# A change to a kernel

A Trainium2 kernel in Tile. Each change is traced through the code before it is run; then its result is given, and at the end why.

## The inputs

From the reference program:

~~~python
D_MODEL = 2048
BATCH = 1
SEQ = 512
DEPTH = 1
ATTN_HEADS = 8
ATTN_HEAD_DIM = 128
ATTN_WIDTH = ATTN_HEADS * ATTN_HEAD_DIM
Q_BLOCK = 128
SSM_WIDTH = D_MODEL // 4
SSM_GROUP = 16
SSM_GROUPS = SSM_WIDTH // SSM_GROUP
SSM_STATE = 64
DT_MIN = 1e-3
DT_MAX = 1e-1
N_BRANCHES = 2
PEER_HEADS = 8
PEER_N_KEYS = 128
PEER_N_EXPERTS = PEER_N_KEYS * PEER_N_KEYS
PEER_QUERY_DIM = 256
PEER_HALF_DIM = PEER_QUERY_DIM // 2
PEER_TOPK = 16
PEER_CHUNK = 128
N_MOD = 6
RMS_EPS = 1e-6
NEG_INF = -1e30
IN_SIZES = (ATTN_WIDTH, ATTN_WIDTH, ATTN_WIDTH, ATTN_HEADS, SSM_WIDTH, D_MODEL, D_MODEL)
IN_WIDTH = sum(IN_SIZES)
IN_SPLIT_POINTS = tuple(int(v) for v in np.cumsum(IN_SIZES)[:-1])
kernel_name = "hybrid_s5_fox_peer_block"
~~~

The reference program's inputs, by name, type and shape:

~~~text
x: float32 [1, 512, 2048]
c: float32 [1, 2048]
w_ada: float32 [1, 2048, 12288]
b_ada: float32 [1, 12288]
norm1_w: float32 [1, 2048]
w_in: float32 [1, 2048, 7688]
b_forget: float32 [1, 8]
q_norm_w: float32 [1, 128]
k_norm_w: float32 [1, 128]
ssm_A_re: float32 [1, 32, 64]
ssm_A_im: float32 [1, 32, 64]
ssm_log_dt: float32 [1, 32]
ssm_B_re: float32 [1, 32, 64, 16]
ssm_B_im: float32 [1, 32, 64, 16]
ssm_C_re: float32 [1, 32, 16, 64]
ssm_C_im: float32 [1, 32, 16, 64]
ssm_D: float32 [1, 32, 16]
w_glu: float32 [1, 512, 512]
b_glu: float32 [1, 512]
w_ssm_up: float32 [1, 512, 2048]
w_attn_up: float32 [1, 1024, 2048]
w_out: float32 [1, 2048, 2048]
norm2_w: float32 [1, 2048]
w_peer_q: float32 [1, 2048, 2048]
peer_sub_keys: float32 [1, 8, 2, 128, 128]
peer_u: float32 [1, 16384, 2048]
peer_v: float32 [1, 16384, 2048]
~~~

## The kernel

This version passes the check below. Parts that the changes do not touch are left out, as marked.

~~~python
from contextlib import ExitStack
import concourse.bass as bass
import concourse.tile as tile
from concourse import mybir
from concourse.masks import make_identity
F32 = mybir.dt.float32
F32R = mybir.dt.float32r
I32 = mybir.dt.int32
U32 = mybir.dt.uint32
BF = mybir.dt.bfloat16
AF = mybir.ActivationFunctionType
ALU = mybir.AluOpType
PSUM = bass.MemoryType.PSUM
DRAM = bass.MemoryType.DRAM
P = 128
S = 512
D = 2048
KT = D // P
NH = 8
TT = S // P
EPS = 1e-6
NEG = -1e30
TM = S - P
NX = 32
TS = P + NX
TD = S - TS
REP = P // NX if NX else 0
NSX = NX
XS = 0.8
XV = 0.4
PV = 5
GH = 7
VB = 3
LN = 3
VF = 3
LG = 8
WP = 7
XP = 5
TODO = ('', 't', 't', 'g', 't', 'g', 't', 'g')
PE_ROWS = (2, 3, 5, 6, 7, 12)
NA = 3
XT = 5
WT = (0, 1)
NT = 4
W3 = 0
WV = ()
ST = 1
S0 = 75
RS = (0, 1, 3, 4, 5, 6, 7)
SH = (0,) * 8 + (2,) * 8
TW = -(-TD // 32) * 32
CH = [(c, min(P, TD - c)) for c in range(0, TD, P)]
PI = 3.14159265358979
TWO_PI_HI = 6.28125
TWO_PI_MID = 0.0019350051879882812
TWO_PI_LO = 3.0199159819567e-07
MAGIC = 12582912.0
class Builder:
    def __init__(self, ctx, tc, a, out, dbg=None, stop=None):
        self.ctx, self.tc, self.nc, self.a, self.out = ctx, tc, tc.nc, a, out
        self.dbg = dbg or {}
        self.stop = stop
        self.uid = 0
        self.early = []
        self.bg = []
    def pool(self, es, name, bufs=1, space=None, side=None, **kw):
        k = dict(name=name, bufs=bufs, **kw)
        if space is not None:
            k["space"] = space
        if side is not None:
            k["side"] = side
        return es.enter_context(self.tc.tile_pool(**k))
    def t(self, pool, shape, dt=F32, tag=None, bufs=None):
        self.uid += 1
        k = {}
        if bufs is not None:
            k["bufs"] = bufs
        return pool.tile(list(shape), dt, tag=tag, name=f"{tag}_{self.uid}", **k)
    def dump(self, name, ap):
        if name in self.dbg:
            dst, f = self.dbg[name]
            self.nc.sync.dma_start(f(dst), ap)
    def mm3(self, ps, lhi, llo, rhi, rlo, start, stop):
        mm = self.nc.tensor.matmul
        mm(ps, lhi, rhi, start=start, stop=False)
        mm(ps, lhi, rlo, start=False, stop=False)
        mm(ps, llo, rhi, start=False, stop=stop)
    def split(self, hi, lo, src, lo_eng=None):
        nc = self.nc
        nc.scalar.copy(hi, src)
        return (lo_eng or nc.vector).tensor_sub(lo, src, hi.bitcast(F32))
    def wload(self, w2d, k0, nk, c0, cols, perm=None):
        nc = self.nc
        wf = self.t(self.wpool, [P, nk, cols], F32, "wf")
        if perm == "cols":
            n = cols // 4
            for k in range(nk):
                nc.sync.dma_start(wf[:, k].rearrange("p (g c) -> p g c", g=4),
                                  w2d[(k0 + k) * P:(k0 + k + 1) * P].rearrange("p (g c) -> p g c", g=4)
                                  [:, :, c0:c0 + n])
        else:
            nc.sync.dma_start(wf, w2d[k0 * P:(k0 + nk) * P, c0:c0 + cols].rearrange("(k p) c -> p k c", p=P))
        return wf
    def wunit(self, w2d, k0, nk, c0, cols, perm=None):
        with self.tc.high_priority(4000):
            wf = self.early.pop(0) if self.early else self.wload(w2d, k0, nk, c0, cols, perm)
            hi = self.t(self.wpool, [P, nk, cols], F32R, "whi", bufs=2)
            lo = self.t(self.wpool, [P, nk, cols], F32R, "wlo", bufs=2)
            if perm == "cols":
                for k in range(nk):
                    a, b = (w[:, k].rearrange("p (n g c) -> p n g c", g=4, c=32) for w in (hi, lo))
                    self.split(a, b, wf[:, k].rearrange("p (g n c) -> p n g c", g=4, c=32))
            else:
                self.split(hi, lo, wf)
        return hi, lo
    def background(self, *gens):
        self.bg.extend(gens)
    def tick(self):
        for b in self.bg:
            b[2] += b[1]
            while b[2] >= 1 and b[0]:
                b[2] -= 1
                try:
                    next(b[0][0])
                except StopIteration:
                    b[0].pop(0)
                    b[2] += 1
    def flush(self, b):
        while b[0]:
            for _ in b[0].pop(0):
                pass
    def proj(self, w2d, nk, c0, cols, act, pool, tag):
        nn = cols // P
        ps = [self.t(pool, [P, S], F32, tag) for _ in range(nn)]
        for k0 in range(0, nk, 4):
            hi, lo = self.wunit(w2d, k0, 4, c0, cols)
            for n in range(nn):
                for k in range(4):
                    ah, al = act(k0 + k)
                    c = slice(n * P, (n + 1) * P)
                    self.mm3(ps[n], hi[:, k, c], lo[:, k, c], ah, al, k0 + k == 0, k0 + k == nk - 1)
            self.tick()
        return ps
    def proj_tok(self, w2d, nk, c0, act, pool, tag):
        mm = self.nc.tensor.matmul
        ps = [self.t(pool, [P, 2, 256], F32, tag) for _ in range(2)]
        for k0 in range(0, nk, 4):
            hi, lo = self.wunit(w2d, k0, 4, c0, 256)
            for t in range(TT):
                o = ps[t // 2][:, t % 2, :]
                for k in range(4):
# ... lines 152 to 155 left out
                    mm(o, al, hi[:, k, :], start=False, stop=kk == nk - 1, skip_group_check=True)
            self.tick()
        return ps
    def exp_small(self, pool, x, shape, tag):
        V = self.nc.vector
# ... lines 161 to 165 left out
        V.tensor_scalar(n, x, 1.4426950408889634, None, op0=ALU.mult)
        yield
        V.tensor_scalar(n, n, MAGIC, None, op0=ALU.add)
        yield
        V.tensor_scalar(n, n, MAGIC, None, op0=ALU.subtract)
# ... lines 171 to 182 left out
        V.tensor_scalar(n, n, 127.0, None, op0=ALU.add)
# ... lines 184 to 186 left out
        V.tensor_scalar(e, e, 23, None, op0=ALU.arith_shift_left)
# ... lines 188 to 190 left out
    def rsqrt(self, r, v, tmp):
        nc = self.nc
        nc.scalar.activation(r, v, AF.Sqrt)
        nc.vector.reciprocal(r, r)
        nc.vector.tensor_mul(tmp, r, r)
        nc.vector.tensor_mul(tmp, tmp, v)
        nc.vector.tensor_scalar(tmp, tmp, -0.5, 1.5, op0=ALU.mult, op1=ALU.add)
        nc.vector.tensor_mul(r, r, tmp)
# ... lines 199 to 236 left out
    def ada(self, m, q, pool, bufs=None, tag="adaw"):
# ... lines 238 to 253 left out
    def mcol(self, m, k):
        return self.modc[:, m * KT + k:m * KT + k + 1]
    def pcol(self, m, k):
        return self.modp[:, (m - 2) * KT + k:(m - 2) * KT + k + 1]
    def permute(self, pool, m0, n):
# ... lines 259 to 262 left out
        rows = self.t(pool, [r, P], F32, "pmr", bufs=1)
        nc.scalar.copy(rows, tp[0:r])
        nc.sync.dma_start(self.md[m0 - 2:m0 - 2 + n].rearrange("m (k c) -> (m k) c", c=P), rows)
        back = self.t(pool, [r, 4, 32], F32, "pmb", bufs=1)
# ... lines 267 to 272 left out
    def start(self, es, w_u, then):
        nc, V, G = self.nc, self.nc.vector, self.nc.gpsimd
# ... lines 275 to 281 left out
        for q in range(4):
            for n in range(KT):
# ... lines 284 to 286 left out
                if q and n in WT:
                    seq.append(("w", q - 1, WT.index(n)))
        at = len(seq) - W3
        seq[at:at] = [("w", 3, c) for c in range(2)]
        tiles = {}
        free = [(ap, "adaw", NA)] * NA + [(self.wpool, "wf", None)] * 3
        def load():
            while seq and (free or seq[0][0] == "x"):
                key = seq.pop(0)
                if key[0] == "x":
                    t = self.t(xp, [P, D], F32, "xt", bufs=TT)
# ... lines 298 to 313 left out
        def take(*key):
            t, slot = tiles.pop(key)
            free.append(slot)
            return t
# ... lines 318 to 393 left out
        def share(q, ws):
            for n in range(4):
                hi, lo = ws[n // 2]
                cc = slice(n % 2 * P, (n % 2 + 1) * P)
                for k in range(4):
                    kk = 4 * q + k
                    ah, al = self.h[kk]
                    self.mm3(ups[n], hi[:, k, cc], lo[:, k, cc], ah, al, kk == 0, kk == KT - 1)
                    yield
        first = self.s5_loads()
        load()
        s5 = self.s5_setup(first)
        for _ in range(S0):
# ... lines 407 to 444 left out
        for _ in pend:
            pass
        for _ in s5:
# ... lines 448 to 470 left out
    def s5_setup(self, loads):
        nc, a, cp = self.nc, self.a, self.cpool
        J = 16
# ... lines 474 to 488 left out
        def nt(tag):
            return self.t(self.s5w, [P, J], F32, tag)
# ... lines 491 to 634 left out
    def s5_tile(self, m, jj, bt, u):
# ... lines 636 to 643 left out
        def v(x):
            return x.rearrange("p (c t) -> p c t", c=4)
        V = nc.vector
# ... lines 647 to 674 left out
        def v(x):
            return x.rearrange("p (c t) -> p c t", c=4)
# ... lines 677 to 747 left out
    def v_tok(self, pss):
        out = []
        for b in range(2):
            v = self.t(self.apool, [P, 2, 256], F32, "a")
            self.nc.scalar.copy(v, pss[b])
            out.append(v)
        return out
# ... lines 755 to 764 left out
        def score(t):
            n = (t + 1) * P
            q0 = slice(t * P, n)
            sm = self.t(ap, [P, 2], F32, "sm", bufs=4)
            ps = self.t(self.ptp, [P, S], F32, "tp")
            nc.tensor.matmul(ps[:, 0:n], q[:, q0], k[:, 0:n], start=True, stop=True)
            s = ss[t] = self.t(ap, [P, S], F32, "S", bufs=3)
            nc.vector.scalar_tensor_tensor(s[:, 0:n], ps[:, 0:n], self.cq[:, t, h:h + 1], ncum[:, 0:n],
                                           op0=ALU.add, op1=ALU.add)
            nc.vector.tensor_add(s[:, q0], s[:, q0], self.mask)
            nc.vector.tensor_reduce(sm[:, 0:1], s[:, 0:n], op=ALU.max, axis=mybir.AxisListType.X, negate=True)
            nc.scalar.activation(s[:, 0:n], s[:, 0:n], AF.Exp, bias=sm[:, 0:1], accum_out=sm[:, 1:2])
            nc.vector.reciprocal(sm[:, 1:2], sm[:, 1:2])
            nc.scalar.activation(s[:, 0:n], s[:, 0:n], AF.Copy, scale=sm[:, 1:2])
        def trans(t):
            n = (t + 1) * P
            s = ss.pop(t)
            pt = self.t(self.ptp, [P, S], F32, "tp")
            for j in range(t + 1):
                nc.tensor.transpose(pt[:, j * P:(j + 1) * P], s[:, j * P:(j + 1) * P], self.ident)
            pT = pts[t] = self.t(ap, [P, S], F32, "PT", bufs=2)
            nc.scalar.copy(pT[:, 0:n], pt[:, 0:n])
        def value(t):
            pT = pts.pop(t)
            po = self.t(self.ptp, [P, P], F32, "tp")
            c = slice((h % 2) * P, (h % 2) * P + P)
            for j in range(t + 1):
                nc.tensor.matmul(po, v[j // 2][:, j % 2, c], pT[:, j * P:(j + 1) * P], start=j == 0, stop=j == t)
            nc.scalar.copy(y[:, t * P:(t + 1) * P], po)
# ... lines 794 to 805 left out
        gs = []
# ... lines 807 to 824 left out
    def gates(self, jp, pool, tag):
        nc, w = self.nc, self.a["w_in"][0]
        r = []
        for base in (3592, 5640):
            ps = self.proj(w, KT, base + jp * 256, 256, lambda k: self.h[k], self.pmm, "mm")
            for i in range(2):
                sg = self.t(pool, [P, S], F32, tag)
                nc.scalar.activation(sg, ps[i], AF.Sigmoid)
                r.append(sg)
        return r
    def merge(self, jp, sg, ys, ya):
        nc = self.nc
        pu = self.proj(self.a["w_ssm_up"][0], 4, jp * 256, 256, lambda k: ys[k], self.pmx, "mx")
        for i in range(2):
            nc.vector.tensor_mul(sg[i], sg[i], pu[i])
        pa = self.proj(self.a["w_attn_up"][0], 8, jp * 256, 256, lambda k: ya[k], self.pmx, "mx")
        for i in range(2):
            nc.vector.tensor_mul(sg[2 + i], sg[2 + i], pa[i])
            m = self.t(self.apool, [P, S], F32, "a")
            nc.gpsimd.tensor_add(m, sg[i], sg[2 + i])
            self.dump(f"mg{jp * 2 + i}", m)
            self.mg.append(m)
    def wout(self, es):
# ... lines 848 to 858 left out
        def load(q):
            xl = self.t(rp, [P, 16, P], F32, "xl", bufs=2)
            for g in (0, 2, 1, 3):
                nc.sync.dma_start(xl[g * 32:(g + 1) * 32], x2t[g, :, :, q * P:(q + 1) * P])
            xls.append(xl)
        load(0)
        for q in range(4):
# ... lines 866 to 875 left out
            for i in range(4):
# ... lines 877 to 881 left out
                if n == 0:
                    nc.scalar.activation(self.sacc, x2, AF.Square)
                elif n == KT - 1:
                    self.slast = self.t(self.n2p, [P, S], F32, "dg")
                    nc.scalar.activation(self.slast, x2, AF.Square)
# ... lines 887 to 895 left out
    def rows(self, row, src, n, e):
# ... lines 897 to 902 left out
        for gi, m in ((0, P), (1, NX)):
            if m:
                nc.scalar.copy(row[0:m, gi, :, k4 * 32:k4 * 32 + 32], tp[0:m, gi].rearrange("p (g c) -> p g c", g=4))
        if k4 == 3:
            for gi, m in ((0, P), (1, NX)):
# ... lines 908 to 910 left out
    def norm2(self, hss):
        nc, rp = self.nc, self.n2p
        ps = self.t(self.ptp, [P, TT], F32, "tp")
        for t in range(TT):
            for i, sq in enumerate((self.sacc, self.slast)):
                nc.tensor.matmul(ps[:, t:t + 1], sq[:, t * P:(t + 1) * P], self.ones[:, 0:1], start=i == 0, stop=i == 1)
        ms, rs, tm = (self.t(rp, [P, TT], F32, f"n2{x}") for x in range(3))
        nc.vector.tensor_scalar(ms, ps, 1.0 / D, EPS, op0=ALU.mult, op1=ALU.add)
        self.rsqrt(rs, ms, tm)
        dg = self.t(rp, [P, S], F32, "dg").rearrange("p (t c) -> p t c", t=TT)
        for t in range(TT):
            nc.vector.tensor_scalar(dg[:, t], self.ident, rs[:, t:t + 1], None, op0=ALU.mult)
        rb = self.t(self.pA, [P, S], F32, "A", bufs=2)
        for t in range(TT):
            nc.tensor.matmul(rb[:, t * P:(t + 1) * P], self.ones, dg[:, t], start=True, stop=True)
        a2 = self.t(rp, [P, KT], F32, "a2")
        nc.vector.scalar_tensor_tensor(a2, self.modp[:, 2 * KT:3 * KT], 1.0, self.col1[:, 112:128],
                                       op0=ALU.add, op1=ALU.mult)
        self.h2 = []
        self.h2s = []
        yield
        hfs = []
        def scaled(k):
            if k < KT:
                hf = self.t(rp, [P, S], F32, "hf", bufs=3)
                nc.vector.scalar_tensor_tensor(hf, self.x2[k], a2[:, k:k + 1], rb, op0=ALU.mult, op1=ALU.mult)
                hfs.append(hf)
        scaled(0)
        for k in range(KT):
            scaled(k + 1)
            hf, sh = hfs.pop(0), self.pcol(3, k)
            for pool, c, dst in ((self.h2p, slice(P, S), self.h2), (self.h2sp, slice(0, P), self.h2s)):
                n = c.stop - c.start
                hi, lo = self.t(pool, [P, n], F32R, "hi", bufs=KT), self.t(pool, [P, n], F32R, "lo", bufs=KT)
                nc.scalar.activation(hi, hf[:, c], AF.Identity, bias=sh)
                nc.vector.scalar_tensor_tensor(lo, hf[:, c], sh, hi.bitcast(F32), op0=ALU.add, op1=ALU.subtract)
                dst.append((hi, lo))
            hs = self.t(rp, [P, TS], F32, "hs", bufs=4)
            nc.gpsimd.tensor_scalar(hs, hf[:, 0:TS], 1.0, sh, op0=ALU.mult, op1=ALU.add)
            hss.append(hs)
            yield
    def norm2_rows(self, hss):
        for k in range(KT):
            if k % 4 == 0:
                row = self.t(self.n2p, [P, 2, 4, P], F32, "row", bufs=1)
            self.rows(row, hss.pop(0), k, 0)
            yield
    def top16(self, l, pool, n):
        V = self.nc.vector
        for v, i, src in l:
            V.max(out=v[:, 0:8], in_=src)
        for v, i, src in l:
            V.max_index(i[:, 0:8], v[:, 0:8], src)
        ws = [self.t(pool, [P, n], F32, "tk", bufs=2) for _ in l]
        for w, (v, i, src) in zip(ws, l):
            V.match_replace(out=w, in_to_replace=v[:, 0:8], in_values=src, imm_value=-3.0e38)
        for w, (v, i, src) in zip(ws, l):
            V.max(out=v[:, 8:16], in_=w)
        for w, (v, i, src) in zip(ws, l):
            V.max_index(i[:, 8:16], v[:, 8:16], w)
    def routes(self, es, norm, rows, opened, early):
        nc, V, G = self.nc, self.nc.vector, self.nc.gpsimd
        pq = self.pool(es, "pq", 1, PSUM)
        w2 = self.a["w_peer_q"][0]
        mm = nc.tensor.matmul
        wfs, ws, todo = {}, {}, []
        NU = NH * 4
        def load(u):
            if u < NU:
                wfs[u] = self.t(self.wpool, [P, 4, 256], F32, "wf")
                for g in (0, 2, 1, 3):
                    r0, c0 = g * S + u % 4 * P, u // 4 * 256
                    nc.sync.dma_start(wfs[u][g * 32:(g + 1) * 32],
                                      w2[r0:r0 + P, c0:c0 + 256].rearrange("(k p) c -> p k c", p=32))
        def split(u):
            if u < NU:
                hi = self.t(self.wpool, [P, 4, 256], F32R, "whi", bufs=2)
                lo = self.t(self.wpool, [P, 4, 256], F32R, "wlo", bufs=2)
                self.split(hi, lo, wfs.pop(u), G)
                ws[u] = hi, lo
                load(u + 3)
        def tick():
            while todo:
                try:
                    next(todo[0])
                    return
                except StopIteration:
                    todo.pop(0)
        self.skn = []
        def keys(h):
            if h < NH:
                skn = self.t(self.h2sp, [P, 2, P], F32, "skn", bufs=2)
                nc.sync.dma_start(skn, self.a["peer_sub_keys"][0][h].rearrange("t n d -> n t d"))
                self.skn.append(skn)
# ... lines 1005 to 1008 left out
        for _ in range(LN):
            next(norm)
        for h in range(NH):
            pd = [self.t(pq, [P, TM], F32, "pd", bufs=3) for n in range(2)]
            pss = self.t(pq, [P, 256], F32, "ps", bufs=1)
            for j in range(4):
                hi, lo = ws.pop(4 * h + j)
                split(4 * h + j + 1)
                if j == 3:
# ... lines 1018 to 1020 left out
                def dense(n, k):
                    kk = 4 * j + k
                    c = slice(n * P, (n + 1) * P)
                    a, b = self.h2[kk]
                    self.mm3(pd[n], hi[:, k, c], lo[:, k, c], a, b, kk == 0, kk == KT - 1)
                def first(k):
                    kk = 4 * j + k
                    a, b = self.h2s[kk]
                    mm(pss, a, hi[:, k], start=kk == 0, stop=False)
                    mm(pss, a, lo[:, k], start=False, stop=False)
                    mm(pss, b, hi[:, k], start=False, stop=kk == KT - 1)
                if h == 0:
                    for k in range(4):
                        for n in range(2):
                            dense(n, k)
                        first(k)
                        next(norm, None)
                        next(rows)
                    continue
                for n in range(2):
                    for k in range(4):
                        dense(n, k)
                    tick()
                for k in range(4):
                    first(k)
                tick()
            if h == 0:
                ep = opened()
                rt = self.rt = [self.t(self.rtp, [P, TT, NH, 16], F32, f"rt{x}") for x in range(3)]
                iota = self.t(ep, [P, 16], F32, "io16")
                G.iota(iota, pattern=[[1, 16]], base=0, channel_multiplier=0, allow_small_or_imprecise_dtypes=True)
            qs = self.t(ep, [P, 2, P], F32, "qs", bufs=2)
            qt = self.t(ep, [P, 2, S], F32, "qt", bufs=2)
            for i in range(2):
                nc.scalar.copy(qt[:, i, P:S], pd[i])
            nc.scalar.copy(qs.rearrange("p t d -> p (t d)"), pss)
            todo.append(self.choose(h, ep, qs, qt, iota))
        return (x for g in todo for x in g)
    def choose(self, h, ep, qs, qt, iota):
        nc, V, G = self.nc, self.nc.vector, self.nc.gpsimd
        mm = nc.tensor.matmul
        rt = self.rt
        skn = self.skn.pop(0)
        yield
        tp = self.t(self.ptp, [P, 2, 2, P], F32, "tp")
        for i in range(2):
            nc.tensor.transpose(tp[:, 0, i], qs[:, i], self.ident)
        for i in range(2):
            nc.tensor.transpose(tp[:, 1, i], skn[:, i], self.ident)
        skt = self.t(ep, [P, 2, P], F32, "skt", bufs=2)
        nc.scalar.copy(qt[:, :, 0:P], tp[:, 0])
        nc.scalar.copy(skt, tp[:, 1])
        yield
        sv = self.t(ep, [P, TT, 2, 16], F32, "sv", bufs=2)
        si = self.t(ep, [P, TT, 2, 16], U32, "si", bufs=2)
        scs = []
        for i in range(2):
            pc = self.t(self.ptp, [P, TT, P], F32, "tp")
            for t in range(TT):
                mm(pc[:, t], qt[:, i, t * P:(t + 1) * P], skt[:, i], start=True, stop=True)
            sc = self.t(ep, [P, TT, P], F32, "sc", bufs=2)
            nc.scalar.copy(sc, pc)
            scs.append(sc)
        yield
        for i in range(2):
            for t in range(0, TT, 2):
                self.top16([(sv[:, t + e, i], si[:, t + e, i], scs[i][:, t + e]) for e in range(2)], ep, P)
                yield
        tv = self.t(ep, [P, TT, 16], F32, "tv", bufs=2)
        ti = self.t(ep, [P, TT, 16], U32, "ti", bufs=2)
        for t in range(0, TT, 2):
            l = []
            for e in range(t, t + 2):
                cd = self.t(ep, [P, 16, 16], F32, "cd", bufs=2)
                V.tensor_tensor(cd, sv[:, e, 0, :, None].to_broadcast([P, 16, 16]),
                                sv[:, e, 1, None, :].to_broadcast([P, 16, 16]), op=ALU.add)
                l.append((tv[:, e], ti[:, e], cd.rearrange("p a b -> p (a b)")))
            yield
            self.top16(l, ep, 256)
            yield
        w = rt[2][:, :, h, :]
        sm = self.t(ep, [P, TT, 1], F32, "smx", bufs=2)
        tv2 = self.t(ep, [P, TT, 16], F32, "tv2", bufs=2)
        V.tensor_sub(tv2, tv, tv[:, :, 0:1].to_broadcast([P, TT, 16]))
        sf = self.t(ep, [P, TT, 2, 16], F32, "sf", bufs=2)
        V.tensor_copy(sf, si)
        es = []
        for i in range(2):
            u = self.t(ep, [P, TT, 16], U32, "ru", bufs=2)
            V.tensor_scalar(u, ti, 4 if i == 0 else 15, None,
                            op0=ALU.logical_shift_right if i == 0 else ALU.bitwise_and)
            f = self.t(ep, [P, TT, 16], F32, "rf", bufs=2)
            V.tensor_copy(f, u)
            eq = self.t(ep, [P, TT * 16, 16], F32, "eq", bufs=2)
            V.tensor_tensor(eq, f.rearrange("p t s -> p (t s)")[:, :, None].to_broadcast([P, TT * 16, 16]),
                            iota[:, None, :].to_broadcast([P, TT * 16, 16]), op=ALU.is_equal)
            e4 = eq.rearrange("p (t s) r -> p t s r", t=TT)
            G.tensor_mul(e4, e4, sf[:, :, i, None, :].to_broadcast([P, TT, 16, 16]))
            es.append(e4)
        yield
        nc.scalar.activation(tv2, tv2, AF.Exp)
        yield
        for i in range(2):
            V.tensor_reduce(rt[i][:, :, h, :], es[i], op=ALU.add, axis=mybir.AxisListType.X)
        V.tensor_reduce(sm, tv2, op=ALU.add, axis=mybir.AxisListType.X)
        V.reciprocal(sm, sm)
        V.tensor_mul(w, tv2, sm.to_broadcast([P, TT, 16]))
    def spread(self, es, rt):
        nc, V, G = self.nc, self.nc.vector, self.nc.gpsimd
        sp = self.pool(es, "spread", side="right")
        iota = self.t(sp, [P, P], F32, "io")
        if TW > TD:
            G.memset(iota, 0.0)
            for r in range(0, TW - TD, 4):
                n = min(4, TW - TD - r)
                nc.sync.dma_start(self.wd[:, :, TD + r:TD + r + n],
                                  iota[:, None, 0:n * 32].to_broadcast([P, 4, n * 32]).rearrange(
                                      "p g (t c) -> p g t c", c=32))
        G.iota(iota, pattern=[[1, P]], base=0, channel_multiplier=0, allow_small_or_imprecise_dtypes=True)
        f2 = [r.rearrange("p t h s -> p t (h s)") for r in rt]
        cols = []
        for i in range(3):
            tp = self.t(self.ptp, [P, TM], F32, "tp")
            for t in range(1, TT):
                nc.tensor.transpose(tp[:, (t - 1) * P:t * P], f2[i][:, t], self.ident)
            c = self.t(sp, [P, TD], F32, f"col{i}")
            nc.scalar.copy(c, tp[:, NX:TM])
            cols.append(c)
        V.scalar_tensor_tensor(self.idf, f2[0][:, 0:2], 128.0, f2[1][:, 0:2], op0=ALU.mult, op1=ALU.add)
# ... lines 1150 to 1156 left out
        B = 4
        io = iota[:, None, :].to_broadcast([P, B, P])
        NG = TD // B
        built = []
        ev = None
        def col(i, n):
            return cols[i][:, n * B:(n + 1) * B, None].to_broadcast([P, B, P])
        for n in range(NG + 2):
# ... lines 1165 to 1183 left out
            if n >= 2:
                la, rb = built.pop(0)
                e = (n - 2) % 2
                ps = self.t(self.pep, [P, B, P], F32, "V", bufs=4)
                if e == 0:
                    ev = self.t(sp, [P, 4, 2 * B, 32], F32, "ev", bufs=2)
                for q in range(B):
                    nc.tensor.matmul(ps[:, q], la[:, q], rb[:, q], start=True, stop=True)
                nc.scalar.copy(ev[:, :, e * B:(e + 1) * B].rearrange("p g q c -> p q g c"),
                               ps.rearrange("p q (g c) -> p q g c", g=4))
                if e:
# ... lines 1195 to 1197 left out
    def gathered(self, gp):
        nc, V, G = self.nc, self.nc.vector, self.nc.gpsimd
        u, v = self.a["peer_u"][0], self.a["peer_v"][0]
        NS = NH * 16
        groups = [(NS, self.ids, self.rt[2][:, 0].rearrange("p h s -> p (h s)"))]
        if NX:
            groups.append((NSX, self.idxi, self.idx[:, 1]))
        todo = []
        for gi, (n, ids, _) in enumerate(groups):
            todo += [(src, ids, s) for src in (u, v) for s in range(n)] + [(None, gi, 0)]
        q = []
        def ahead():
            if todo:
                src, ids, s = todo.pop(0)
                g = self.t(gp, [P, D], F32, "g", bufs=3)
                if src is None:
                    nc.sync.dma_start(g[0:NX if ids else P], self.hx[P if ids else 0:TS if ids else P, 1])
                else:
                    G.indirect_dma_start(out=g, out_offset=None, in_=src,
                                         in_offset=bass.IndirectOffsetOnAxis(ap=ids[:, s:s + 1], axis=0))
                q.append(g)
        used = [0]
        def ahead_g():
            while used[0]:
                used[0] -= 1
                ahead()
        self.ahead_g = ahead_g
        def rows(e, gi):
            t = self.t(gp, [P, D], F32, "big", bufs=1)
            if gi == 0:
                nc.sync.dma_start(t, self.hx[0:P, e])
            else:
                for r in range(REP):
                    nc.sync.dma_start(t[r * NX:(r + 1) * NX], self.hx[P:TS, e])
            return t
        hr = rows(0, 0)
        for _ in range(3):
            ahead()
        yield
        for gi, (n, _, w) in enumerate(groups):
# ... lines 1238 to 1242 left out
            for s in range(n):
                g = q.pop(0)
                V.scalar_tensor_tensor(g, g, 1.0, hr, op0=ALU.mult, op1=ALU.mult, accum_out=av[:, s:s + 1])
                used[0] += 1
                yield
            nc.scalar.activation(av, av, AF.Gelu)
            yield
            V.tensor_mul(av, av, w)
            acc = self.t(gp, [P, D], F32, "big", bufs=1)
            for s in range(n):
                g = q.pop(0)
                if s == 0:
                    V.tensor_scalar(acc, g, av[:, 0:1], None, op0=ALU.mult)
# ... lines 1256 to 1260 left out
            if gi:
                rsum = self.t(gp, [P, NX], F32, "rsum")
                V.tensor_copy(rsum, self.ident[:, 0:NX])
                for r in range(1, REP):
                    V.tensor_add(rsum, rsum, self.ident[:, r * NX:(r + 1) * NX])
            x2 = q.pop(0)
            for c4 in range(4):
                c = slice(c4 * S, (c4 + 1) * S)
# ... lines 1269 to 1289 left out
    def experts(self, route):
        nc, V, G = self.nc, self.nc.vector, self.nc.gpsimd
        E = 128
        ND0 = self.nd0
        up = self.up
        with ExitStack() as es:
# ... lines 1296 to 1299 left out
            def load_u(i):
                if i < E:
                    t = ufs[i] = self.t(up, [P, 4, S], F32, "uf", bufs=2)
                    for g in (0, 2, 1, 3):
                        nc.sync.dma_start(t[g * 32:(g + 1) * 32], u[i, g])
            def load_v(n):
                if n >= 2 * E - 8:
                    n = {0: 0, 2: 2, 4: 4, 6: 6}.get(n - 2 * E + 8)
                    if n is not None:
                        t = self.t(up, [P, 4, S], F32, "uf", bufs=2)
                        nc.sync.dma_start(t, v2[E // 4 - 1, :, :, n * 256:(n + 2) * 256])
                        for i in range(2):
                            vfs[2 * E - 8 + n + i] = t[:, :, i * 256:(i + 1) * 256]
                else:
                    t = vfs[n] = self.t(vp, [P, 4, 256], F32, "vf", bufs=VF)
                    nc.sync.dma_start(t, v2[n // 8, :, :, (n % 8) * 256:(n % 8 + 1) * 256])
            def split_v(n):
                if n < 4 * E:
                    vhi = self.t(vp, [P, 4, P], F32R, "vhi", bufs=VB)
                    vlo = self.t(vp, [P, 4, P], F32R, "vlo", bufs=VB)
                    self.split(vhi, vlo, vfs[n // 2][:, :, n % 2 * P:n % 2 * P + P], G)
                    vsp[n] = vhi, vlo
                    if n % 2:
                        vfs.pop(n // 2)
                        load_v(n // 2 + VF)
            def trans_u(i, c):
                ut = self.t(up, [P, 4, P], F32, "ut", bufs=2)
                V.transpose(ut.rearrange("p k (b e) -> p k b e", e=32),
                            ufs[i][:, :, c * P:(c + 1) * P].rearrange("p b (k e) -> p k b e", e=32))
                hi = self.t(up, [P, 4, P], F32R, "uhi", bufs=5)
                lo = self.t(up, [P, 4, P], F32R, "ulo", bufs=5)
                self.split(hi, lo, ut, V if c % 2 == 0 and i >= ND0 else G)
                if c == 3:
                    ufs.pop(i)
                    load_u(i + 2)
                return hi, lo
            def score(i, c, hl):
                for k in range(4):
                    kk = 4 * c + k
                    a, b = (x[:, NX:TM] for x in self.h2[kk])
                    self.mm3(pas[i], hl[0][:, k], hl[1][:, k], a, b, kk == 0, kk == KT - 1)
            def gelu(i, f=AF.Gelu):
                ga = self.t(up, [P, TD], F32, "ga", bufs=4)
                nc.scalar.activation(ga, pas.pop(i), f)
                return ga
            pas = {}
            def scores(i, cur, mid):
                nxt = []
                pas[i] = self.t(self.pA, [P, TD], F32, "A", bufs=2)
                for c in range(4):
                    score(i, c, cur[c])
                    if i + 1 < E:
                        nxt.append(trans_u(i + 1, c))
                    mid(c)
                return gelu(i, AF.Copy), nxt
            wts = {}
            def load_w(i):
                if i < E:
                    wt = wts[i] = self.t(vp, [P, TW], F32, "wt", bufs=3)
                    nc.sync.dma_start(wt, self.wd[i].rearrange("g (t j) c -> (g t) (j c)", t=32))
            def times(ga, i):
                pw = self.t(vp, [P, TW], F32, "wT", bufs=1)
                V.transpose(pw.rearrange("p (t j) -> p j t", t=32), wts.pop(i).rearrange("p (j c) -> p j c", c=32))
                V.tensor_mul(ga, ga, pw[:, 0:TD])
                load_w(i + 3)
            def halves(ga):
                ghi = self.t(ep, [P, TD], F32R, "ghi", bufs=GH)
                glo = self.t(ep, [P, TD], F32R, "glo", bufs=7)
                self.split(ghi, glo, ga)
                return ghi, glo
            def value(quad, gs, dt):
                vhi, vlo = vsp.pop(16 * quad + dt)
                po = self.t(self.pep, [P, TD], F32, "V", bufs=4)
                for e in range(4):
                    self.mm3(po, vhi[:, e], vlo[:, e], gs[e][0], gs[e][1], e == 0, e == 3)
                if quad == 0:
                    nc.scalar.copy(acc[:, dt], po)
                else:
                    V.tensor_add(acc[:, dt], acc[:, dt], po)
                split_v(16 * quad + dt + VB)
            nxt = []
            def early(j):
                if j < 2:
                    load_u(j)
                else:
                    for c in (0, 1) if j == 2 else (2, 3):
                        nxt.append(trans_u(0, c))
            rest = route(early)
            n = 0
            def deferred(tick):
                nonlocal n, nxt
                ga, nxt = scores(n, nxt, lambda c: tick())
                nc.sync.dma_start(self.gd[n], ga)
                n += 1
            def last():
                next(rest, None)
            while n < self.prep:
                deferred(last)
            for _ in rest:
                pass
            self.end_routes()
            self.pep = self.pool(es, "pep", 1, PSUM)
            gat = self.gathered(self.pool(es, "gath", side="right"))
            def step(*_):
                next(gat, None)
            vp = self.pool(es, "exv")
            for i in range(VF):
                load_v(i)
            with ExitStack() as ds:
                spread = self.spread(ds, self.rt)
                deferred(lambda: None)
                next(spread)
                left, k = TD // 4 + 2, 4 * (ND0 - 3 - n)
                credit = 0.0
                def mid():
                    nonlocal credit, k
                    credit += left / k
                    while credit > 0.5:
                        credit -= 1
                        next(spread, None)
                    self.ahead_g and self.ahead_g()
                self.ahead_g = None
                while n < ND0 - 3:
                    deferred(mid)
                    step()
                for _ in spread:
                    pass
            ep = self.pool(es, "ex")
            acc = self.t(ep, [P, KT, TD], F32, "acc")
            for i in range(3):
                load_w(i)
            gas = []
            def load_ga(i):
                if i < ND0:
                    ga = self.t(up, [P, TD], F32, "ga", bufs=4)
                    nc.sync.dma_start(ga, self.gd[i])
                    gas.append(ga)
            load_ga(0)
            while n < ND0:
                deferred(self.ahead_g)
                step()
            for i in range(VB):
                split_v(i)
            if True:
                for i in range(1, 3):
                    load_ga(i)
                prev, gs = [], []
                extra = 0.0
                for i in range(E):
                    full = i >= ND0
                    extra += XS if full else XV
                    more = extra >= 1
                    extra -= more
                    if full:
                        pas[i] = self.t(self.pA, [P, TD], F32, "A", bufs=2)
                        cur, nxt = nxt, []
                        todo = dict(enumerate(TODO))
                        if not more:
                            todo[XP] = ""
                    else:
                        todo = {5: "g", 7: "g" if more else ""}
                    for p in range(0 if full else 4, 8):
                        if not full and p == PV:
                            ga = gas.pop(0)
                            nc.scalar.activation(ga, ga, AF.Gelu)
                            times(ga, i)
                            load_ga(i + 3)
                        if p < 4:
                            score(i, p, cur[p])
                            if p == 3:
                                ga = gelu(i)
                        elif i >= 4:
                            value(i // 4 - 1, prev, 4 * (i % 4) + p - 4)
                        self.ahead_g()
                        if full and p == WP:
                            times(ga, i)
                        w = todo.get(p, "") if i >= 4 else ""
                        if i < 4:
                            w = ""
                        for x in w:
                            if x == "g" and (i < E - 1 or p < LG):
                                step()
                            elif x == "t" and i + 1 < E:
                                nxt.append(trans_u(i + 1, len(nxt)))
                    gs.append(halves(ga))
                    if i % 4 == 3:
                        prev, gs = gs, []
                xs = []
                def load_x(dt):
                    if dt < KT:
                        x = self.t(up, [P, S], F32, "uhi", bufs=5)
                        src = self.x2d[dt // 4, 4 * (dt % 4):4 * (dt % 4) + 4]
                        nc.sync.dma_start(x[:, 0:TD], src.rearrange("k c t -> (k c) t"))
                        xs.append(x)
                def finish(q):
                    for t, (c, n) in enumerate(CH):
                        ps = self.t(self.ptp, [P, 4, P], F32, "tp")
                        for d in range(4):
                            nc.tensor.transpose(ps[0:n, d], acc[:, 4 * q + d, c:c + n], self.ident)
                        o = self.t(up, [P, S], F32, "ulo", bufs=5)
                        nc.scalar.copy(o[0:n], ps[0:n].rearrange("p d c -> p (d c)"))
                        nc.sync.dma_start(self.out[0, TS + c:TS + c + n, q * S:(q + 1) * S], o[0:n])
                for dt in range(4):
                    load_x(dt)
                for dt in range(KT):
                    value(E // 4 - 1, prev, dt)
                    V.scalar_tensor_tensor(acc[:, dt], acc[:, dt], self.mcol(5, dt), xs.pop(0)[:, 0:TD],
                                           op0=ALU.mult, op1=ALU.add)
                    load_x(dt + 4)
                    self.ahead_g()
                    step()
                    if dt % 4 == 1 and dt > 4:
                        finish(dt // 4 - 1)
                for _ in gat:
                    self.ahead_g()
                finish(3)
    def build(self):
# ... lines 1517 to 1520 left out
        self.yd = [self.t(self.dram, [P, S], F32, f"yd{h}") for h in range(NH)]
        self.x2d = self.t(self.dram, [4, KT, 32, TD], F32, "x2d")
        self.md = self.t(self.dram, [3, D], F32, "md")
        self.nd0 = 24
        self.gd = [self.t(self.dram, [P, TD], F32, f"gd{i}") for i in range(self.nd0)]
        self.hx = self.t(self.dram, [TS, 2, D], F32, "hx")
        self.wd = self.t(self.dram, [P, 4, TW, 32], F32, "wd")
# ... lines 1528 to 1607 left out
        self.ids = self.t(self.rtp, [P, P], I32, "ids")
        if NX:
            self.idx = self.t(self.rtp, [P, 2, NSX], F32, "idx")
            self.idxi = self.t(self.rtp, [P, NSX], I32, "idxi")
        self.h2p = self.pool(left, "h2d")
        self.up = self.pool(left, "up")
        e1 = ctx.enter_context(ExitStack())
        self.h2sp = self.pool(e1, "h2s")
        pmx.close()
        ppm.close()
        self.pA = self.pool(ctx, "pA", 1, PSUM)
        def opened():
            n2.close()
            apool.close()
            return self.pool(e1, "ep")
        def end_routes():
            e1.close()
            right.close()
        self.end_routes = end_routes
        hss = []
        norm = self.norm2(hss)
        self.prep = 6
        with tc.manual_schedule():
            self.experts(lambda early: self.routes(e1, norm, self.norm2_rows(hss), opened, early))
def make(tc, args, out, dbg=None, stop=None):
    with ExitStack() as ctx:
        Builder(ctx, tc, args, out, dbg, stop).build()
_INS = ["x", "c", "w_ada", "b_ada", "norm1_w", "w_in", "b_forget", "q_norm_w", "k_norm_w",
        "ssm_A_re", "ssm_A_im", "ssm_log_dt", "ssm_B_re", "ssm_B_im", "ssm_C_re", "ssm_C_im", "ssm_D",
        "w_glu", "b_glu", "w_ssm_up", "w_attn_up", "w_out", "norm2_w", "w_peer_q", "peer_sub_keys",
        "peer_u", "peer_v"]
def kernel(**inputs):
    import numpy as np
    from concourse import bacc
    from concourse.bass_utils import run_bass_kernel_spmd
    nc = bacc.Bacc("TRN2", target_bir_lowering=False, num_devices=1)
    arrays, args = {}, {}
    for name in _INS:
        arr = np.ascontiguousarray(inputs[name])
        arrays[f"in_{name}_dram"] = arr
        args[name] = nc.dram_tensor(f"in_{name}_dram", arr.shape, mybir.dt.from_np(arr.dtype),
                                    kind="ExternalInput").ap()
    out = nc.dram_tensor("out_0_dram", (1, S, D), F32, kind="ExternalOutput").ap()
# ... lines 1651 to 1655 left out
~~~

## The check

Each version is built for the chip and then run in the instruction-level simulator with its race detector on. The run must end, and the outputs must be finite and agree with the reference within bounds. A version can fail by a data race, a semaphore race, a deadlock, NaN or inf, wrong values, a read of memory that it has not written, or a refusal by the build. The simulator fills memory that was never written with NaN and refuses most reads of bytes that still belong to an earlier tile. Tile gives a tile its slot at its first write; tiles of one tag take their slots in the order in which the code first writes them, while other ready work may be reordered; a deadlock over slots is found when the kernel is built.

## Change 1, to the kernel above

~~~diff
--- before.py
+++ after.py
@@ -29,8 +29,8 @@
 XS = 0.8
 XV = 0.4
 PV = 5
-GH = 7
 VB = 3
+QA = -6
 LN = 3
 VF = 3
 LG = 8
@@ -1088,15 +1088,16 @@
                 yield
         tv = self.t(ep, [P, TT, 16], F32, "tv", bufs=2)
         ti = self.t(ep, [P, TT, 16], U32, "ti", bufs=2)
-        for t in range(0, TT, 2):
+        def pairs(t):
             l = []
             for e in range(t, t + 2):
                 cd = self.t(ep, [P, 16, 16], F32, "cd", bufs=2)
                 V.tensor_tensor(cd, sv[:, e, 0, :, None].to_broadcast([P, 16, 16]),
                                 sv[:, e, 1, None, :].to_broadcast([P, 16, 16]), op=ALU.add)
                 l.append((tv[:, e], ti[:, e], cd.rearrange("p a b -> p (a b)")))
-            yield
-            self.top16(l, ep, 256)
+            return l
+        for t in range(0, TT, 2):
+            self.top16(pairs(t), ep, 256)
             yield
         w = rt[2][:, :, h, :]
         sm = self.t(ep, [P, TT, 1], F32, "smx", bufs=2)
@@ -1117,11 +1118,14 @@
             e4 = eq.rearrange("p (t s) r -> p t s r", t=TT)
             G.tensor_mul(e4, e4, sf[:, :, i, None, :].to_broadcast([P, TT, 16, 16]))
             es.append(e4)
-        yield
+            if i == 0:
+                yield
         nc.scalar.activation(tv2, tv2, AF.Exp)
         yield
         for i in range(2):
             V.tensor_reduce(rt[i][:, :, h, :], es[i], op=ALU.add, axis=mybir.AxisListType.X)
+            if i == 0:
+                yield
         V.tensor_reduce(sm, tv2, op=ALU.add, axis=mybir.AxisListType.X)
         V.reciprocal(sm, sm)
         V.tensor_mul(w, tv2, sm.to_broadcast([P, TT, 16]))
@@ -1357,14 +1361,17 @@
                 if i < E:
                     wt = wts[i] = self.t(vp, [P, TW], F32, "wt", bufs=3)
                     nc.sync.dma_start(wt, self.wd[i].rearrange("g (t j) c -> (g t) (j c)", t=32))
-            def times(ga, i):
+            def weights(i):
                 pw = self.t(vp, [P, TW], F32, "wT", bufs=1)
                 V.transpose(pw.rearrange("p (t j) -> p j t", t=32), wts.pop(i).rearrange("p (j c) -> p j c", c=32))
-                V.tensor_mul(ga, ga, pw[:, 0:TD])
                 load_w(i + 3)
+                return pw[:, 0:TD]
+            def times(ga, i):
+                V.tensor_mul(ga, ga, weights(i))
+            def pair():
+                return self.t(ep, [P, TD], F32R, "ghi", bufs=7), self.t(ep, [P, TD], F32R, "glo", bufs=7)
             def halves(ga):
-                ghi = self.t(ep, [P, TD], F32R, "ghi", bufs=GH)
-                glo = self.t(ep, [P, TD], F32R, "glo", bufs=7)
+                ghi, glo = pair()
                 self.split(ghi, glo, ga)
                 return ghi, glo
             def value(quad, gs, dt):
@@ -1434,18 +1441,52 @@
                     ga = self.t(up, [P, TD], F32, "ga", bufs=4)
                     nc.sync.dma_start(ga, self.gd[i])
                     gas.append(ga)
-            load_ga(0)
+            def weigh(i):
+                ga = gas.pop(0)
+                nc.scalar.activation(ga, ga, AF.Gelu)
+                times(ga, i)
+                load_ga(i + 3)
+                return ga
+            prev, gs = [], []
+            def quad():
+                late = mul = None
+                for i in range(6):
+                    if late:
+                        V.tensor_sub(*late)
+                        late = None
+                    if mul:
+                        V.tensor_mul(*mul)
+                        ghi, glo = pair()
+                        nc.scalar.copy(ghi, mul[0])
+                        late = glo, mul[0], ghi.bitcast(F32)
+                        prev.append((ghi, glo))
+                        mul = None
+                    if i < 4:
+                        ga = gas.pop(0)
+                        nc.scalar.activation(ga, ga, AF.Gelu)
+                        mul = ga, ga, weights(i)
+                        load_ga(i + 3)
+                    yield
+            at = 4 * (n - ND0)
+            first = quad()
+            def tick():
+                nonlocal at
+                self.ahead_g()
+                if at >= QA:
+                    next(first, None)
+                at += 1
+            for i in range(3):
+                load_ga(i)
             while n < ND0:
-                deferred(self.ahead_g)
+                deferred(tick)
                 step()
             for i in range(VB):
                 split_v(i)
+            for _ in first:
+                pass
             if True:
-                for i in range(1, 3):
-                    load_ga(i)
-                prev, gs = [], []
                 extra = 0.0
-                for i in range(E):
+                for i in range(4, E):
                     full = i >= ND0
                     extra += XS if full else XV
                     more = extra >= 1
@@ -1460,23 +1501,17 @@
                         todo = {5: "g", 7: "g" if more else ""}
                     for p in range(0 if full else 4, 8):
                         if not full and p == PV:
-                            ga = gas.pop(0)
-                            nc.scalar.activation(ga, ga, AF.Gelu)
-                            times(ga, i)
-                            load_ga(i + 3)
+                            ga = weigh(i)
                         if p < 4:
                             score(i, p, cur[p])
                             if p == 3:
                                 ga = gelu(i)
-                        elif i >= 4:
+                        else:
                             value(i // 4 - 1, prev, 4 * (i % 4) + p - 4)
                         self.ahead_g()
                         if full and p == WP:
                             times(ga, i)
-                        w = todo.get(p, "") if i >= 4 else ""
-                        if i < 4:
-                            w = ""
-                        for x in w:
+                        for x in todo.get(p, ""):
                             if x == "g" and (i < E - 1 or p < LG):
                                 step()
                             elif x == "t" and i + 1 < E:
@@ -1626,7 +1661,7 @@
         self.end_routes = end_routes
         hss = []
         norm = self.norm2(hss)
-        self.prep = 6
+        self.prep = 5
         with tc.manual_schedule():
             self.experts(lambda early: self.routes(e1, norm, self.norm2_rows(hss), opened, early))
 def make(tc, args, out, dbg=None, stop=None):
~~~

### Trace

1. Hunks, in order.
- Constants: `GH` goes (both tags now say literal 7) and `QA = -6` arrives.
- `choose`: `pairs(t)` builds two "cd" tiles, and the yields move.
- `times` is cut into `weights` (tag "wT", wt slots) and the multiply. `pair()` takes "ghi" and "glo".
- `experts`: new `weigh`, `quad` and `tick`. `load_ga(1)` and `load_ga(2)` move before the last deferred scores (tag "ga", bufs=4, pool `up`).
- Main loop: starts at 4, `weigh(i)` replaces the inline lines, and the `i >= 4` guards go.
- `self.prep` goes from 6 to 5.

2. `choose`. Does "cd" bufs=2 hold? `pairs(t)` writes two cd tiles. `top16` reads them in `max`, `max_index` and `match_replace`, all before the next `pairs`. Two live tiles fit two slots. `ws` takes two "tk" after the cd writes, as before. `eq` takes two slots, both held by `es` until the reduces. The yield between them only lets other work in, and one `choose` generator runs at a time (`todo[0]`). `tv2` gets its Exp before the `sm` reduce. The values are unchanged.

3. `choose` yield count. Before: three, four for top16, four for pairs, two at the end, 13 in all. After: three, four, two, then one after i=0, one after Exp, one after the first reduce, 12 in all. Whatever is left is drained by `for _ in rest: pass`, before `self.end_routes()`. Nothing is dropped.

4. `prep = 5`. `while n < self.prep` gives n=5, and `deferred(lambda: None)` gives 6. Then k = 4*(24-3-6) = 60 and left = 352/4+2 = 90, so credit grows by 1.5 a call over 15 deferreds of 4 calls. n reaches 21 and the spread is drained afterwards. `gd[0..2]` were stored long before. This closes.

5. Names. `at = 4 * (n - ND0)` = 4*(21-24) = -12. `tick` declares `nonlocal at`. `scores` calls `mid(c)`, and `deferred` wraps it as `lambda c: tick()`, so no argument is missing. `self.ahead_g` is set to None, then the first `step()` enters `gathered`, which sets it. 15 steps precede the new `tick`, so the call is legal. `prev` and `gs` exist before `quad` runs. `value(quad, ...)` has its own parameter of that name.

6. Tick schedule. Deferred 21: at = -12..-9, no quad step. Deferred 22: at = -8, -7, then -6 (step 0, c=2) and -5 (step 1, c=3). Deferred 23: -4, -3, -2, -1, steps 2 to 5. Six yields are used up, and `for _ in first` only ends the generator. `prev` gets four pairs, at steps 1 to 4, in the order 0..3, so `value(0, prev, ...)` at i=4 finds them.

7. Operands. `tensor_mul(ga, ga, pw)`, `scalar.copy(ghi, ga)` and `tensor_sub(glo, ga, ghi.bitcast(F32))` are the operations of `times` and `split`, cut across steps. "wT" bufs=1: step i multiplies the old pw before `weights(i)` writes the next, so one slot serves. wts 0..2 are loaded before, and `load_w(i+3)` runs inside `weights`.

8. "ghi"/"glo" bufs=7. Four pairs are live after `quad`. i=4, 5, 6 add three, making seven. The eighth, at i=7, comes after `value(0, ..., 15)` at p=7, the last reader of the old four. This fits.

9. "ga", bufs=4, by hand. `load_ga(0..2)` takes three slots: ga0, ga1, ga2. Deferred 21 writes D21 through `gelu(i, AF.Copy)`, the fourth slot; its store to `gd[21]` frees it. Step 0 pops ga0, and `load_ga(3)` takes D21's slot. All four are full: ga0, ga1, ga2, ga3.

10. Step 1 (still in deferred 22). `V.tensor_mul(*mul)` and `nc.scalar.copy(ghi, mul[0])` use ga0, but its last reader, `V.tensor_sub(*late)`, is only issued at step 2. Then ga1 is gelu'd and `load_ga(4)` wants a fifth tile. Can it get a slot? Not until ga0's sub, which stands later in the code. The old loop had `load_ga(i + 3)` with i, i+1, i+2, i+3 live and `halves` before the next load: four exactly. Alone, a DMA waiting on the SP queue for a later Vector sub need not be a cycle.

11. Next on the tag: after step 1 deferred 22 ends with `nc.scalar.activation(ga, pas.pop(i), f)`, which writes D22. First writes of a tag keep code order, so D22 follows ga4. ga4 takes ga0's slot (after the step 2 sub). D22 then needs the next release. ga1 is the earliest: its mul and `nc.scalar.copy(ghi, mul[0])` are at step 2, and its `tensor_sub` at step 3. ga2 and ga3 finish later, and ga4 is not read until the main loop.

12. Engine order. On ScalarE the D22 activation stands before the step 2 copy of ga1, and the Trainium skill's PSUM page states that ScalarE's queue is strict FIFO. Held in written order, D22 waits for the sub of ga1, the sub waits for the copy into ghi, and the copy sits behind D22 on ScalarE. That is a cycle.

13. Can reordering at build time break it? All this runs inside `with tc.manual_schedule():`, whose code is not printed. If ready work may pass the blocked D22, the step 2 mul, the copy and the step 3 sub go ahead: pas22 and pas23 fit "A" bufs=2, and ghi has room. D22 would then get ga1's slot. If the written order is kept, as the name and the hand-placed prefetches suggest, the allocation can never be satisfied. The lines cannot settle this fully. The other rotations checked (wt, wT, vhi, ghi, cd) release a slot in the code before it is taken again. "ga" at step 1 is the exception.

14. Remaining places. In the main loop at i=4, `weigh` pops ga4; ga5 and ga6 wait, and `load_ga(7)` makes four, with D23 freed by its store to gd[23]. Dropping the guards changes only i<4, which no longer runs. `extra` starts at i=4 and only paces `step()`, and the gather is drained at the end. No wrong value appears.

15. Weighing. Values, shapes and reads check out. The one fault is slot demand on "ga": five live tiles at step 1 against bufs=4, with D22's ScalarE write queued ahead of the copy whose consumer would free its slot. In written order that is a deadlock, found when the kernel is built. Only free reordering inside the manual schedule would let it pass. The forecast is a deadlock.

Verdict before the run: it deadlocks (chance of passing: 25 in 100).

### Result

The version deadlocked.

~~~text
DeadlockException: Deadlock detected!
Tile ga_3310_17424 (needed by I-17425, InstDMACopy from kernel.py::1442) is waiting for a slot of tag 'ga' of pool 'up' (bufs=4); all of that tag's slots are held by ga_3269_17234, ga_3270_17236, ga_3271_17238, ga_3301_17390.
If the tiles on a line above must be live at the same time, raise bufs= for their tag or give some of them another tag.
  line 1686, in kernel: with tile.TileContext(nc) as tc:
~~~

## Trying a fix

Step 10 names the fault, with steps 9, 11 and 12: `ga_3310`, needed by the DMA of `load_ga` (line 1442), is ga4. Holders `ga_3269` to `ga_3271` are ga0 to ga2, and `ga_3301` is ga3. Loads must follow each `tensor_sub`, leaving D22 the fourth slot.

~~~diff
--- before.py
+++ after.py
@@ -1454,4 +1454,5 @@
                     if late:
                         V.tensor_sub(*late)
+                        load_ga(i + 1)
                         late = None
                     if mul:
@@ -1466,5 +1467,4 @@
                         nc.scalar.activation(ga, ga, AF.Gelu)
                         mul = ga, ga, weights(i)
-                        load_ga(i + 3)
                     yield
             at = 4 * (n - ND0)
~~~

Subtractions at steps 2 to 5 free ga0 to ga3 just before ga3 to ga6 are loaded. At most three prefetched or working tiles remain, so D22 and D23 fit the fourth slot. Step 3 finds ga3, and `weigh(4)` finds ga4, ga5 and ga6. No space is added. The remaining risk is a hidden fault in the moved gather steps, the reduced `prep` or left-out lines. Chance of passing: 87 in 100.

The patched version passed the check.

The run confirms that the delayed loads let the build order the kernel and that its values pass; the patched version was not run on a chip. The patch cures the fault for the check, giving up prefetch distance: ga3 is loaded one step before its Gelu. "Loads must follow each `tensor_sub`" is too strong: six slots would hold ga0 to ga4 and D22 by count, if the pool has room, untried.

## Why change 1 failed

Tile's slot rule decides it: a first write on a full tag waits until a tile's last reader is done, and later first writes of that tag wait behind it. Here the release is written after the request and likely stands behind it even per engine, through D22 and the split of `trans_u(24, 0)`. Before the change, `halves(ga)` ended each iteration, so the release stood before the next load.

On a chip. The build stops while the instructions are being ordered, so no program exists and nothing reaches a chip.

The trace in hindsight. Steps 9 and 10 decided it: the slot count, the tag and the late subtraction hold. Step 10 left open whether the load of ga4 could wait harmlessly; the build reports that very request as stuck.

Steps 11 and 12 let ga4 take ga0's slot and sought the cycle at ga1's copy. The message shows ga0 still holding its slot, so the build did not get that far. A nearer chain was passed over: the Vector subtraction of `trans_u(24, 0)` stands before ga0's and needs a ScalarE copy behind D22.

Step 13 left reordering inside `manual_schedule` open; the result settles that none freed ga0. The patched version passed, so no second fault lay behind this one for the check.

To carry over. When a fused step is software-pipelined so that a tile's last reader moves to a later step, recount the live tiles of its tag at each prefetch, including other users of the tag, and check that the release is written before the request that needs it, or at least that nothing the release waits for stands behind that request.
